# A change to a kernel

A Trainium2 kernel in raw Bass for eight cores. Each change is traced through the code before it is run; then its result is given, and at the end why.

## The inputs

From the reference program:

~~~python
D_MODEL = 1024
BATCH = 8
SEQ = 2048
DEPTH = 1
DEC_BATCH = 128
DEC_SEQ = 1
PAST_LEN = 16384
PAGE_SIZE = 128
D_CONV = D_MODEL
CONV_WIDTH = 31
D_POOL = D_MODEL
POOL_WINDOWS = (2, 4, 8, 16)
POOL_GROUPS = len(POOL_WINDOWS)
POOL_GW = D_POOL // POOL_GROUPS
POOL_MAX = 16
D_FF = ((8 * D_MODEL // 3 + 127) // 128) * 128
N_MOD = 9
D_IN = 2 * D_CONV + D_POOL + 2 * D_MODEL
DN_ALPHA = (2.0 * DEPTH) ** 0.25
DN_BETA = (8.0 * DEPTH) ** -0.25
FFN_RES = 0.5
LN_EPS = 1e-5
kernel_name = "gated_conv_pool_macaron_decoder_step"
def setup_inputs(seed: int = 0) -> dict:
    key = jax.random.key(seed)
    ks = jax.random.split(key, 32)
    f32 = jnp.float32
    def nrm(k, shape, scale):
        return jax.random.normal(k, shape, f32) * scale
    def gain(k, shape):
        return 1.0 + 0.05 * jax.random.normal(k, shape, f32)
    L = DEPTH
    return {
        "x_prompt": nrm(ks[0], (BATCH, SEQ, D_MODEL), 1.0),
        "x_sample": nrm(ks[1], (DEC_BATCH, DEC_SEQ, D_MODEL), 1.0),
        "state_conv": nrm(ks[2], (L, DEC_BATCH, CONV_WIDTH - 1, D_CONV), 0.5),
        "state_pool": nrm(ks[3], (L, DEC_BATCH, POOL_MAX - 1, D_POOL), 1.0),
        "c_prompt": nrm(ks[4], (BATCH, D_MODEL), 1.0),
        "c_sample": nrm(ks[5], (DEC_BATCH, D_MODEL), 1.0),
        "w_ada": nrm(ks[6], (L, D_MODEL, N_MOD * D_MODEL), 0.5 * D_MODEL ** -0.5),
        "b_ada": nrm(ks[7], (L, N_MOD * D_MODEL), 0.01),
        "ffn1_w_in": nrm(ks[8], (L, D_MODEL, 2 * D_FF), D_MODEL ** -0.5),
        "ffn1_w_out": nrm(ks[9], (L, D_FF, D_MODEL), DN_BETA * D_FF ** -0.5),
        "ln1_g": gain(ks[10], (L, D_MODEL)),
        "ln1_b": nrm(ks[11], (L, D_MODEL), 0.02),
        "w_in": nrm(ks[12], (L, D_MODEL, D_IN), D_MODEL ** -0.5),
        "conv_w": nrm(ks[13], (L, CONV_WIDTH, D_CONV), CONV_WIDTH ** -0.5),
        "conv_b": nrm(ks[14], (L, D_CONV), 0.02),
        "conv_ln_g": gain(ks[15], (L, D_CONV)),
        "conv_ln_b": nrm(ks[16], (L, D_CONV), 0.02),
        "w_conv_out": nrm(ks[17], (L, D_CONV, D_MODEL), D_CONV ** -0.5),
        "pool_w": nrm(ks[18], (L, POOL_GROUPS, POOL_GW, POOL_GW), POOL_GW ** -0.5),
        "pool_scale": 1.0 + 0.1 * jax.random.normal(ks[19], (L, D_POOL), f32),
        "w_pool_out": nrm(ks[20], (L, D_POOL, D_MODEL), D_POOL ** -0.5),
        "w_out": nrm(ks[21], (L, D_MODEL, D_MODEL), DN_BETA * D_MODEL ** -0.5),
        "ln2_g": gain(ks[22], (L, D_MODEL)),
        "ln2_b": nrm(ks[23], (L, D_MODEL), 0.02),
        "ffn2_w_in": nrm(ks[24], (L, D_MODEL, 2 * D_FF), D_MODEL ** -0.5),
        "ffn2_w_out": nrm(ks[25], (L, D_FF, D_MODEL), DN_BETA * D_FF ** -0.5),
        "ln3_g": gain(ks[26], (L, D_MODEL)),
        "ln3_b": nrm(ks[27], (L, D_MODEL), 0.02),
    }
~~~

## The kernel

This version passes the check below. Parts that the changes do not touch are left out, as marked.

~~~python
import numpy as np
from contextlib import ExitStack
import concourse.bass as bass
import concourse.mybir as mybir
from concourse.bass_utils import run_bass_kernel_spmd
F32 = mybir.dt.float32
BF16 = mybir.dt.bfloat16
AF = mybir.ActivationFunctionType
ALU = mybir.AluOpType
AX = mybir.AxisListType
D = 1024
KC = 8
DFF = 2816
FC = 22
NP = 1024
SW = 16
EPS = 1e-5
ALPHA = 2.0 ** 0.25
EPS_DN = EPS / (ALPHA * ALPHA)
POOL_W = (2, 4, 8, 16)
NSLOT = 4
SLOT = 4096
NQ = 4
NM = 256
NG = 32
ND = 9
GHAL = 8
UH = 6
UR = UH + NM
NTOEP = 7
FO = 4352
PV = {n: i for i, n in enumerate(
    ["ln1_g", "ln1_b", "ln2_g", "ln2_b", "ln3_g", "ln3_b", "conv_b", "cln_g", "cln_b", "pscale"])}
class Grp:
    def __init__(self, name, w, nb):
        self.name = name
        self.W = w
        self.NB = nb
        self.tiles = [(c, nb) for c in range(0, w, nb)]
        self.nt = len(self.tiles)
        self.s = w > NP
GA = Grp("a", 1044, 348)
GB = Grp("b", 1024, 512)
class Op:
    __slots__ = ("eng", "fn", "deps", "marked", "count", "dma_sem", "dma_val")
    def __init__(self, eng, fn, deps):
        self.eng = eng
        self.fn = fn
        self.deps = deps
        self.marked = False
        self.count = 0
        self.dma_sem = None
        self.dma_val = 0
def rect(x):
    if isinstance(x, tuple):
        return x
    es = 2 if x.dtype == BF16 else 4
    dims = x.ap
    row = dims[0][0]
    p0, f0 = divmod(x.offset, row)
    hi = f0 + 1
    for st, n in dims[1:]:
        hi += st * (n - 1)
    return (x.tensor.name, p0, p0 + dims[0][1], f0 * es, hi * es)
class Sched:
    ENGS = ("pe", "act", "dve", "pool", "sp")
    def __init__(self):
        self.ops = {e: [] for e in self.ENGS}
        self.rec = {}
        self.dma_counts = {}
        self.all_ops = []
    def add(self, eng, fn, reads=(), writes=(), dma_sem=None, n_dma=0):
        deps = []
        seen = set()
        op = Op(eng, fn, deps)
        def push(o):
            if id(o) not in seen:
                seen.add(id(o))
                deps.append(o)
        rr = [rect(x) for x in reads]
        ww = [rect(x) for x in writes]
        for n, p0, p1, b0, b1 in rr:
            for r in self.rec.get(n, ()):
                if r[5] and r[0] < p1 and p0 < r[1] and r[2] < b1 and b0 < r[3]:
                    push(r[4])
        for n, p0, p1, b0, b1 in ww:
            keep = []
            for r in self.rec.get(n, ()):
                if r[0] < p1 and p0 < r[1] and r[2] < b1 and b0 < r[3]:
                    push(r[4])
                    if p0 <= r[0] and r[1] <= p1 and b0 <= r[2] and r[3] <= b1:
                        continue
                keep.append(r)
            self.rec[n] = keep
        if dma_sem is not None:
            c = self.dma_counts.get(dma_sem, 0) + 16 * n_dma
            self.dma_counts[dma_sem] = c
            op.dma_sem = dma_sem
            op.dma_val = c
        for n, p0, p1, b0, b1 in rr:
            lst = self.rec.setdefault(n, [])
            if dma_sem is None:
                lst[:] = [r for r in lst if r[5] or r[4].eng != eng or r[4].dma_sem is not None
                          or (r[0], r[1], r[2], r[3]) != (p0, p1, b0, b1)]
            lst.append((p0, p1, b0, b1, op, False))
        for n, p0, p1, b0, b1 in ww:
            self.rec.setdefault(n, []).append((p0, p1, b0, b1, op, True))
        self.ops[eng].append(op)
        self.all_ops.append(op)
        return op
    def finalize(self):
        for op in self.all_ops:
            for d in op.deps:
                if d.dma_sem is None:
                    if d.eng == "pe" and op.eng == "pe":
                        continue
                    d.marked = True
        for e in self.ENGS:
            c = 0
            for op in self.ops[e]:
                if op.marked:
                    c += 1
                    op.count = c
    def emit(self, eng, handle, prog_sems, dma_sems):
        waited = {}
        for op in self.ops[eng]:
            need = {}
            for d in op.deps:
                if d.dma_sem is not None:
                    key, val, sem = ("dma", d.dma_sem), d.dma_val, dma_sems[d.dma_sem]
                else:
                    if d.eng == "pe" and eng == "pe":
                        continue
                    key, val, sem = ("eng", d.eng), d.count, prog_sems[d.eng]
                if waited.get(key, 0) < val:
                    waited[key] = val
                    need[key] = (sem, val)
            for sem, val in need.values():
                handle.wait_ge(sem, val)
            ins = op.fn(handle)
            if op.marked:
                ins.then_inc(prog_sems[eng], 1)
class Background:
    def __init__(self):
        self.gens = []
    def add(self, g):
        self.gens.append(g)
    def step(self, n=1):
        for _ in range(n):
            while self.gens:
                try:
                    next(self.gens[0])
                    break
                except StopIteration:
                    self.gens.pop(0)
    def drain(self):
        while self.gens:
            self.step()
def build_program():
    nc = bass.Bass("TRN2", target_bir_lowering=False)
    S = Sched()
    bg = Background()
    def din(name, shape):
        return nc.dram_tensor(name, list(shape), F32, kind="ExternalInput").ap()
    def dout(name, shape):
        return nc.dram_tensor(name, list(shape), F32, kind="ExternalOutput").ap()
    def dscr(name, shape, dt):
        return nc.dram_tensor(name, list(shape), dt, kind="Internal").ap()
    x_d = {"a": din("x_a", [KC, 128, GA.W]), "b": din("x_b", [KC, 128, GB.W])}
    sconv = din("sconv", [SW, 30, D])
    spool = din("spool", [SW, 15, D])
    sconvT = din("sconvT", [KC, 128, SW * 30])
    spoolT = din("spoolT", [KC, 128, SW * 15])
    c_all = din("c_all", [128, KC * 17])
    w_ada = din("w_ada", [18, 128, SLOT])
    ba_d = din("b_ada", [128, 72])
    pv_d = din("pvec", [128, 80])
    ffn_in_w = [din("ffn1_w_in", [11, 128, SLOT]), din("ffn2_w_in", [11, 128, SLOT])]
    ffn_out_w = [din("ffn1_w_out", [KC, 128, FC * 128]), din("ffn2_w_out", [KC, 128, FC * 128])]
    w_in = din("w_in", [10, 128, SLOT])
    w_co = din("w_conv_out", [2, 128, SLOT])
    w_po = din("w_pool_out", [2, 128, SLOT])
    w_o = din("w_out", [2, 128, SLOT])
    pool_w = din("pool_w", [128, 2048])
    cws_d = din("conv_ws", [128, KC * 31])
    cwv_d = din("conv_wv", [128, NG * 36])
    cpv_d = din("conv_pv", [128, 3 * NG])
    mask_d = din("mask", [128, 128])
    bo_d = din("bones", [128, 128])
    invc_d = din("invc", [128, 64])
    y_d = {"a": dout("y_a", [KC, 128, NP + SW]), "b": dout("y_b", [KC, 128, NP])}
    ncp_d = dout("ncp", [128, KC * 32])
    npp_d = dout("npp", [128, KC * NQ * UH])
    gls_d = dout("gls_o", [128, KC * SW])
    ups_d = dout("ups_o", [128, KC * SW])
    ncs_d = dout("ncs", [SW, 29, D])
    nps_d = dout("nps", [SW, 14, D])
    xr_d = {(n, i): dscr("xr%d%s" % (i, n), [KC, 128, g.W], F32)
            for n, g in (("a", GA), ("b", GB)) for i in (1, 2)}
    wp_dr = dscr("wp_dr", [2, 128, SLOT], BF16)
    tp_dr = dscr("tp_dr", [NG, 128, 36 * 32], BF16)
    es = ExitStack()
    with es:
        def sb(name, shape, dt=F32):
            return es.enter_context(nc.sbuf_tensor(name, list(shape), dt))
        ones_bf = sb("ones_bf", [128, 128], BF16)
        bones = sb("bones_sb", [128, 128], BF16)
        mask = sb("mask_sb", [128, 32, 4], BF16)
        cwv = sb("cwv", [128, NG, 36], BF16)
        cpv = sb("cpv", [128, 3, NG])
        pT = sb("pT", [128, 80])
        baT = sb("baT", [128, 72])
        cws = sb("cws", [128, KC, 31])
        modT = sb("modT", [128, 72, 17])
        cin = sb("cin", [128, KC, 17])
        cT = sb("cT", [128, KC, 17], BF16)
        invc = sb("invc_sb", [128, 4, 4, 4])
        epsT = sb("epsT", [128, 2])
        h_t = {"a": sb("hA", [128, KC, GA.W], BF16), "b": sb("hB", [128, KC, GB.W], BF16)}
        VB = sb("VB", [128, KC * GA.W])
        VS = sb("VS", [128, NG * (GHAL + NM)], BF16)
        ring = sb("ring", [128, NSLOT, SLOT], BF16)
        scr = [sb("scr0", [128, GA.W]), sb("scr1", [128, GA.W])]
        XS = sb("XS", [128, 3, GA.W])
        mean_sb = sb("mean_sb", [128, GA.W])
        rstd_sb = sb("rstd_sb", [128, GA.W])
        R = sb("R", [128, 22976], BF16)
        poolw = sb("poolw", [128, 4, 2, 256], BF16)
        ghalo = sb("ghalo", [128, NG, GHAL], BF16)
        uhalo = sb("uhalo", [128, KC, NQ, UH])
        gls = sb("gls", [128, KC, SW])
        ups = sb("ups", [128, KC, SW])
        ctx = sb("ctx", [128, KC, SW])
        mpv = sb("mpv", [128, KC, SW])
        csb = sb("csb", [128, KC, SW])
        sbf = sb("sbf", [128, KC, 2, SW], BF16)
        ncp_sb = sb("ncp_sb", [128, KC, NQ, 8])
        ts = sb("ts", [128, 6, SW])
        ps = es.enter_context(nc.psum_tensor("ps", [128, 8, 512], F32))
        def hid(g, j):
            return R[:, j * g.W:(j + 1) * g.W]
        pool3 = R[:, 0:8352]
        UPQ = R[:, 8352:8352 + 12576].bitcast(F32).rearrange("p (b q n) -> p b q n", b=6, q=NQ)
        glst = R[:, 20928:22976].rearrange("p (s n) -> p s n", s=2)
        scb = R[:, 20928:21952].rearrange("p (t a n) -> p t a n", t=2, a=2)
        slst = R[:, 18848:22944].rearrange("p (s g n) -> p s g n", s=4, g=4)
        GP = VS[:, :].rearrange("p (g n) -> p g n", n=GHAL + NM)
        tst = VS[:, 0:7 * 1152].rearrange("p (s n) -> p s n", n=1152)
        conv = VB[:, 0:8192].rearrange("p (g n) -> p g n", n=NM)
        sqc = [scr[i // 2][:, (i % 2) * 512:(i % 2) * 512 + 512] for i in range(4)]
        xs_bf = XS[:, :, :].rearrange("p s n -> p (s n)").bitcast(BF16)
        toep = [xs_bf[:, i * 1152:(i + 1) * 1152] for i in range(5)] + [
            poolw[:, :, :, :].rearrange("p a b n -> p (a b n)")[:, 0:1152], cwv[:, :, :].rearrange("p g n -> p (g n)")]
        def chunk(base, g, c):
            return base[:, c * g.W:(c + 1) * g.W]
        SEMS = {}
        def dma(eng, sem, pairs, reads, writes, **kw):
            SEMS.setdefault(sem, None)
            def fn(e):
                ins = None
                for (dst, src) in pairs:
                    ins = e.dma_start(out=dst, in_=src, **kw)
                    ins.then_inc(SEMS[sem], 16)
                return ins
            return S.add(eng, fn, reads=reads, writes=writes, dma_sem=sem, n_dma=len(pairs))
        def dk(name, i):
            return (name, 0, 1, i, i + 1)
        def aps(*xs):
            return [x for x in xs if not isinstance(x, (int, float))]
        def act(out, in_, func, bias=0.0, scale=1.0):
            S.add("act", lambda e: e.activation(out=out, in_=in_, func=func, bias=bias, scale=scale),
                  reads=[in_] + aps(bias, scale), writes=[out])
        def tt(out, in0, in1, op, eng="dve"):
            S.add(eng, lambda e: e.tensor_tensor(out=out, in0=in0, in1=in1, op=op), reads=[in0, in1], writes=[out])
        def stt(out, in0, scalar, in1, op0, op1):
            S.add("dve", lambda e: e.scalar_tensor_tensor(out=out, in0=in0, scalar=scalar, in1=in1, op0=op0, op1=op1),
                  reads=[in0, in1] + aps(scalar), writes=[out])
        def tsc(out, in0, s1, s2, op0, op1):
            S.add("dve", lambda e: e.tensor_scalar(out=out, in0=in0, scalar1=s1, scalar2=s2, op0=op0, op1=op1),
                  reads=[in0] + aps(s1, s2), writes=[out])
        def cpy(out, in_, eng="dve"):
            S.add(eng, lambda e: e.tensor_copy(out=out, in_=in_), reads=[in_], writes=[out])
        def mset(out, v, eng="dve"):
            S.add(eng, lambda e: e.memset(out, v), writes=[out])
        def pb(b, g):
            return ps[:, 3 * b:3 * b + g.nt, 0:g.NB]
        def pbs(b):
            return ps[:, 3 * b + 2, 328:344]
        def P3(ap, g):
            return ap.rearrange("p (t n) -> p t n", n=g.NB)
        def mm(outs, lhs, rhs, nk, order=None, mid=None):
            order = list(range(nk)) if order is None else list(order)
            for i, k in enumerate(order):
                lt, rt = lhs(k), rhs(k)
                if mid is not None and i == nk // 2:
                    mid()
                def fn(e, i=i, lt=lt, rt=rt):
                    ins = None
                    for o, c0, n in outs:
                        ins = e.matmul(o, lt, rt[:, c0:c0 + n], start=(i == 0), stop=(i == nk - 1))
                    return ins
                S.add("pe", fn, reads=[lt] + [rt[:, c0:c0 + n] for _, c0, n in outs], writes=[o for o, _, _ in outs])
        def bank(b, g):
            return [(ps[:, 3 * b + i, 0:n], c0, n) for i, (c0, n) in enumerate(g.tiles)]
        rctr = [0]
        def wblock(src, n=SLOT, key=()):
            s = rctr[0] % NSLOT
            rctr[0] += 1
            m = (n // 256) * 128
            for h, (a, z) in enumerate(((0, m), (m, n))):
                dst = ring[:, s, a:z]
                dma("pool", "w%d%d" % (s, h), [(dst, src[:, a:z])], list(key), [dst], max_dma_last_dim=8192)
            return s
        def sl(s, kn, cw):
            return ring[:, s, 0:kn * cw].rearrange("p (k n) -> p k n", n=cw)
        def modp(m, c):
            return modT[:, m * 8 + c, 0:1]
        def mods(m, c):
            return modT[:, m * 8 + c, 1:17]
        def pv(name, c):
            i = PV[name] * 8 + c
            return pT[:, i:i + 1]
        class Feed:
            def __init__(self, g, src, name, order, c0=0, n=None, slots=None, sem="xi"):
                n = g.W if n is None else n
                self.args = (g, src, name, order, c0, n, sem)
                self.slots = [XS[:, i, 0:n] for i in range(3)] if slots is None else slots
                self.at = 0
                self.got = {}
            def load(self):
                g, src, name, order, c0, n, sem = self.args
                if self.at < len(order):
                    i = self.at % len(self.slots)
                    oc = order[self.at]
                    ap = self.slots[i]
                    dma("sp", sem + str(i), [(ap, src[oc][:, c0:c0 + n])], [dk(name, oc)], [ap])
                    self.got[oc] = ap
                    self.at += 1
            def fill(self):
                while self.at < len(self.slots):
                    self.load()
        gate_f = {2: 0.5 / ALPHA, 5: 0.5 / ALPHA, 8: 0.5 / ALPHA}
        def ada_block(i):
            s = wblock(w_ada[i])
            bank = 6 + (i % 2)
            v = sl(s, KC, 512)
            def fn(e):
                ins = None
                for m in range(4):
                    for k in range(KC):
                        ins = e.matmul(ps[:, bank, m * 17:(m + 1) * 17], v[:, k, m * 128:(m + 1) * 128], cT[:, k, :],
                                       start=(k == 0), stop=(k == KC - 1))
                return ins
            S.add("pe", fn, reads=[ring[:, s, :], cT[:, :, :]], writes=[ps[:, bank, 0:68]])
            pieces = [(2 * i, 2, 0), (8 + 2 * i, 2, 34)] if i < 4 else [(4 * i, 4, 0)]
            for idx, n, o in pieces:
                src = ps[:, bank, o:o + n * 17].rearrange("p (m t) -> p m t", t=17)
                dst = modT[:, idx:idx + n, :]
                bb = baT[:, idx:idx + n].unsqueeze(2).to_broadcast([128, n, 17])
                m = idx // 8
                if m in (1, 4, 7):
                    stt(dst, src, 1.0, bb, ALU.add, ALU.add)
                elif m in gate_f:
                    stt(dst, src, gate_f[m], bb, ALU.mult, ALU.add)
                else:
                    tt(dst, src, bb, ALU.add)
        def h_main(g, c, src, mb, eng):
            hh = h_t[g.name]
            if eng == "dve":
                tsc(hh[:, c, 0:NP], src[:, 0:NP], modp(mb + 1, c), modp(mb, c), ALU.mult, ALU.add)
            else:
                act(hh[:, c, 0:NP], src[:, 0:NP], AF.Identity, bias=modp(mb, c), scale=modp(mb + 1, c))
        def h_samp(g, c, src, mb):
            if g.s:
                hh = h_t[g.name]
                t = ts[:, 4 + c % 2, :]
                tt(t, src[:, NP:NP + SW], mods(mb + 1, c), ALU.mult)
                tt(hh[:, c, NP:NP + SW], t, mods(mb, c), ALU.add)
        def setup():
            dma("sp", "s_c", [(cin[:, :, :], c_all.rearrange("p (c t) -> p c t", t=17))], [], [cin[:, :, :]])
            dma("sp", "s_p", [(baT[:, :], ba_d[:, :]), (pT[:, :], pv_d[:, :])], [], [baT[:, :], pT[:, :]])
            for i in range(4):
                o = VB[:, 2 * i * GA.W:(2 * i + 2) * GA.W].rearrange("p (c n) -> p c n", c=2)
                dma("sp", "s_x%d" % i, [(o, x_d["a"][2 * i:2 * i + 2].rearrange("c p n -> p c n"))], [], [o])
            mset(ones_bf[:, :], 1.0 / D)
            mset(epsT[:, 0:1], EPS)
            mset(epsT[:, 1:2], EPS_DN)
            mset(h_t["a"][:, :, NP + SW:GA.W], 0.0)
            act(cT[:, :, :], cin[:, :, :], AF.Silu)
            for m, f in gate_f.items():
                b = baT[:, m * 8:(m + 1) * 8]
                S.add("dve", lambda e, b=b, f=f: e.tensor_scalar_mul(out=b, in0=b, scalar1=f), reads=[b], writes=[b])
            for i in range(4):
                ada_block(i)
                for c in (2 * i, 2 * i + 1):
                    h_main(GA, c, chunk(VB, GA, c), 0, "dve")
                    h_samp(GA, c, chunk(VB, GA, c), 0)
        def consts_early():
            dma("pool", "s_w", [(mask[:, :, :], mask_d.rearrange("p (c q) -> p c q", q=4)),
                                (cwv[:, :, :], cwv_d.rearrange("p (g n) -> p g n", n=36))],
                [], [mask[:, :, :], cwv[:, :, :]])
            dma("sp", "s_k", [(cws[:, :, :], cws_d.rearrange("p (c k) -> p c k", k=31)),
                              (cpv[:, :, :], cpv_d.rearrange("p (r g) -> p r g", g=NG)),
                              (invc[:, :, :, :], invc_d.rearrange("p (g q m) -> p g q m", g=4, q=4))],
                [], [cws[:, :, :], cpv[:, :, :], invc[:, :, :, :]])
        def consts_late():
            dma("pool", "s_v", [(bones[:, :], bo_d[:, :])], [], [bones[:, :]])
        def build_toep(gi):
            o = tst[:, gi % 7, :]
            tt(o.rearrange("p (d c q) -> p d c q", d=ND, q=4), mask[:, :, :].unsqueeze(1).to_broadcast([128, ND, 32, 4]),
               cwv[:, gi, :].rearrange("p (d q) -> p d q", q=4).unsqueeze(2).to_broadcast([128, ND, 32, 4]), ALU.mult)
            dma("sp", "tw%d" % (gi % 7), [(tp_dr[gi], o)], [o], [dk("tp_dr", gi)])
        def gen_h0b():
            f = Feed(GB, x_d["b"], "x_b", list(range(KC)), slots=[XS[:, 0, 0:GB.W], XS[:, 1, 0:GB.W]])
            f.fill()
            for c in range(KC):
                h_main(GB, c, f.got[c], 0, "act")
                f.load()
                yield
        def sample_loads(src, n):
            o = VS[:, 0:2 * KC * n].bitcast(F32).rearrange("p (c n) -> p c n", n=n)
            dma("sp", "sx%d" % n, [(o, src.rearrange("c p n -> p c n"))], [], [o])
            return o
        def sample_conv_state(buf, c):
            a3 = buf[:, c, :].rearrange("p (s k) -> p s k", k=30)
            w = cws[:, c, 0:30].unsqueeze(1).to_broadcast([128, SW, 30])
            tt(a3, a3, w, ALU.mult)
            o = ctx[:, c, :]
            S.add("dve", lambda e: e.tensor_reduce(out=o, in_=a3, axis=AX.X, op=ALU.add), reads=[a3], writes=[o])
            b = pv("conv_b", c)
            S.add("dve", lambda e: e.tensor_scalar_add(out=o, in0=o, scalar1=b), reads=[o, b], writes=[o])
        def sample_pool_state(buf, c):
            w = POOL_W[c // 2]
            a3 = buf[:, c, :].rearrange("p (s k) -> p s k", k=15)[:, :, 16 - w:15]
            o = mpv[:, c, :]
            S.add("dve", lambda e: e.tensor_reduce(out=o, in_=a3, axis=AX.X, op=ALU.add), reads=[a3], writes=[o])
            if w > 2:
                S.add("dve", lambda e: e.tensor_scalar_mul(out=o, in0=o, scalar1=1.0 / w), reads=[o], writes=[o])
        def fold_loads():
            o = VS[:, FO:FO + SLOT].bitcast(F32)
            dma("sp", "s_pw", [(o, pool_w[:, :])], [], [o])
        def fold_scale():
            o = VS[:, FO:FO + SLOT].bitcast(F32)
            for i in range(8):
                f = 0.5 if i < 2 else 1.0
                tsc(poolw[:, i // 2, i % 2, :], o[:, i * 256:(i + 1) * 256], pv("pscale", i), f, ALU.mult, ALU.mult)
        def fold_src(half):
            o = 0 if half else FO
            return VS[:, o:o + SLOT]
        def fold_weight(half):
            dma("pool", "s_wp%d" % half, [(fold_src(half), w_po[half])], [], [fold_src(half)], max_dma_last_dim=8192)
# ... lines 452 to 457 left out
            def fn(e):
                ins = None
                for j in range(2):
                    ins = e.matmul(bk, poolw[:, gi, j, ic * 128:(ic + 1) * 128], wsrc[:, 2 * gi + j, :], start=(j == 0), stop=(j == 1))
                return ins
# ... lines 463 to 465 left out
        def shift_state():
            dma("sp", "sshift", [(ncs_d[:, :, :], sconv[:, 1:30, :]), (nps_d[:, :, :], spool[:, 1:15, :])], [], [])
# ... lines 468 to 481 left out
        def lnsum(g, i, r0, n):
            hh = h_t[g.name]
            return hh[:, 2 + 2 * i:4 + 2 * i, :].rearrange("p c n -> p (c n)").bitcast(F32)[:, r0:r0 + n]
# ... lines 485 to 509 left out
            def later():
                if first:
                    held_first[0] = (v, sq)
                    return
                for i, a in ((0, v), (1, sq)):
                    acc = lnsum(g, i, r0, n)
                    src = held_first[0][i] if held_first[0] is not None else acc
                    dst = hh[:, i, r0:r0 + n] if last else acc
                    tt(dst, src, a, ALU.add)
                held_first[0] = None
# ... lines 520 to 524 left out
        def flush_sums():
            while pend:
                pend.pop(0)()
        def ffn_out(g, f, gm, get, hook, mid=None):
            for oc in range(KC):
                s = wblock(ffn_out_w[f][oc], FC * 128)
                v = sl(s, FC, 128)
                b = oc % 2
                mm(bank(b, g), lambda k, v=v: v[:, k, :], lambda k: hid(g, k), FC, mid=mid and (lambda: mid(oc)))
                resid(g, pb(b, g), pbs(b), oc, gm, get(oc))
                hook(oc)
        def feeder(feed):
            def get(oc):
                ap = feed.got[oc]
                if oc > 0:
                    feed.load()
                return ap
            return get
        def ln_stats(g, c0, n):
            hh = h_t[g.name]
            a, b = hh[:, 0, c0:c0 + n], hh[:, 1, c0:c0 + n]
            p6, p7 = ps[:, 6, 0:n], ps[:, 7, 0:n]
            def st(e):
                e.matmul(p6, ones_bf[:, :], a, start=True, stop=True)
                return e.matmul(p7, ones_bf[:, :], b, start=True, stop=True)
            S.add("pe", st, reads=[a, b, ones_bf[:, :]], writes=[p6, p7])
            finish_stats(p6, p7, mean_sb[:, c0:c0 + n], rstd_sb[:, c0:c0 + n])
        def finish_stats(p6, p7, ms, rs_):
            act(ms, p6, AF.Copy)
            act(rs_, p6, AF.Square)
            tt(rs_, p7, rs_, ALU.subtract)
        def rstd_of(rs_, i):
            act(rs_, rs_, AF.Ln, bias=epsT[:, i:i + 1])
            act(rs_, rs_, AF.Exp, scale=-0.5)
# ... lines 559 to 591 left out
        def pieces(b, g, c0, c1):
            out = []
            while c0 < c1:
                t, o = divmod(c0, g.NB)
                n = min(c1 - c0, g.NB - o)
                out.append((ps[:, 3 * b + t, o:o + n], c0, n))
                c0 += n
            return out
        UORD = (6, 0, 4, 2, 7, 1, 5, 3)
        def wpk(h):
            return ("wp_dr", 0, 1, 8 * h, 8 * h + 8)
        def mixer(g, x1name, x1src):
# ... lines 604 to 606 left out
            def pooled(c):
                return pool3[:, c * g.W:(c + 1) * g.W]
            def siluln(c):
                return chunk(VS, g, c)
            def merged(c):
                return pool3[:, c * g.W:(c + 1) * g.W]
            mset(GP[:, :, 0:GHAL], 0.0) if first else cpy(GP[:, :, 0:GHAL], ghalo[:, :, :])
            def glu_move(c):
                st = glst[:, c % 2, :]
                pairs = [(GP[:, 4 * c + i, GHAL:], st[32 * i:32 * i + 32, :].rearrange("c (q m) -> c q m", q=NQ)) for i in range(4)]
                dma("sp", "gr%d" % (c % 2), pairs, [st], [GP[:, 4 * c:4 * c + 4, GHAL:]])
            def tload(gi):
                if gi < NG:
                    o = toep[gi % NTOEP]
                    dma("sp", "tl%d" % (gi % NTOEP), [(o, tp_dr[gi])], [dk("tp_dr", gi)], [o])
# ... lines 622 to 653 left out
                def cmm(e):
                    ins = None
                    for t in range(2):
                        gi = 2 * u + t
                        for d in range(ND):
                            ins = e.matmul(ps[:, bk, t * NM:(t + 1) * NM], toep[gi % NTOEP][:, d * 128:(d + 1) * 128],
                                           GP[:, gi, GHAL - d:GHAL - d + NM], start=(d == 0), stop=(d == ND - 1))
                    return ins
# ... lines 662 to 682 left out
            for i, c in enumerate(UORD):
# ... lines 684 to 690 left out
                U, P, Q = UPQ[:, 3 * b], UPQ[:, 3 * b + 1], UPQ[:, 3 * b + 2]
# ... lines 692 to 736 left out
            def gate_mm(oc, s):
                v = sl(s, KC, 512)
                cc = oc % 4
                mm(bank(0, g), lambda k: v[:, k, cc * 128:(cc + 1) * 128], hrhs, KC)
                act(P3(scr[oc % 2][:, 0:g.W], g), pb(0, g), AF.Tanh, scale=0.5)
            def conv_stats(e):
                ins = None
                for t in range(2):
                    ins = e.matmul(ps[:, 6, :], bones[:, :], scb[:, t].rearrange("p a n -> p (a n)"), start=(t == 0), stop=(t == 1))
                return ins
            ms, rsd = mean_sb[:, 512:512 + NM], rstd_sb[:, 512:512 + NM]
            def conv_norm():
                S.add("pe", conv_stats, reads=[scb[:, :, :, :], bones[:, :]], writes=[ps[:, 6, :]])
                finish_stats(ps[:, 6, 0:NM], ps[:, 6, NM:512], ms, rsd)
                rstd_of(rsd, 0)
# ... lines 752 to 779 left out
                def fn(e):
                    ins = None
                    for c in range(KC):
                        ins = e.matmul(so, ones_bf[:, :], sbf[:, c].rearrange("p a n -> p (a n)"), start=(c == 0), stop=(c == KC - 1))
                    return ins
# ... lines 785 to 850 left out
            def stat_mm(c):
                def fn(e):
                    e.matmul(p6, ones_bf[:, :], hh[:, c, c0:c0 + n], start=(c == 0), stop=(c == KC - 1))
                    return e.matmul(p7, ones_bf[:, :], h_t["a"][:, c, c0:c0 + n], start=(c == 0), stop=(c == KC - 1))
                S.add("pe", fn, reads=[hh[:, c, c0:c0 + n], h_t["a"][:, c, c0:c0 + n], ones_bf[:, :]], writes=[p6, p7])
# ... lines 856 to 887 left out
        def hook_f1in_a(j):
            if j == 1:
                consts_early()
            if j >= 2 and j % 2 == 0 and j <= 12:
                ada_block(4 + (j - 2) // 2)
            if j in (15, 19):
                ada_block(10 + (j - 15) // 4)
            if j >= 6:
                build_toep(2 * (j - 6))
                build_toep(2 * (j - 6) + 1)
            if j == 20:
                consts_late()
        ffn_in(GA, 0, hook_f1in_a)
        h0b = gen_h0b()
        def hook_f1out_a(oc):
            next(h0b, None)
            if oc == 0:
                next(h0b, None)
            if oc in (1, 4):
                ada_block(12 + oc // 4)
# ... lines 908 to 930 left out
        def hook_f1out_b(oc):
            if oc == 2:
                fold_weight(1)
            if oc:
                fold_step(2 * oc)
                fold_step(2 * oc + 1)
        def mid_f1out_b(oc):
            if oc == 1:
                fold_step(0)
                fold_step(1)
# ... lines 941 to 951 left out
        def hook_f2in_a(j):
            bg.step(1)
            if j in (4, 9):
                ada_block(16 + j // 9)
            if j == 16:
                shift_state()
# ... lines 958 to 967 left out
        prog_sems = {k: es.enter_context(nc.semaphore("prog_" + k)) for k in Sched.ENGS}
        for n in list(SEMS):
            SEMS[n] = es.enter_context(nc.semaphore("d_" + n))
        with nc.Block() as block:
            @block.tensor
            def _(e):
                S.emit("pe", e, prog_sems, SEMS)
            @block.scalar
            def _(e):
                S.emit("act", e, prog_sems, SEMS)
            @block.vector
            def _(e):
                S.emit("dve", e, prog_sems, SEMS)
            @block.gpsimd
            def _(e):
                S.emit("pool", e, prog_sems, SEMS)
            @block.sync
            def _(e):
                S.emit("sp", e, prog_sems, SEMS)
                for n, total in S.dma_counts.items():
                    e.wait_ge(SEMS[n], total)
    return nc
_NC_CACHE = {}
def _consts():
    mask = np.zeros((128, 32, 4), np.float32)
    bones = np.zeros((128, 128), np.float32)
    for p in range(128):
        mask[p, p // 4, :] = 1.0
        bones[p, p % 4::4] = 1.0 / D
    invc = np.zeros((128, 4, 4, 4), np.float32)
    for g, w in enumerate(POOL_W):
        for q in range(4):
            for m in range(4):
                invc[:, g, q, m] = 1.0 / min(w, 4 * m + q + 1)
    return mask.reshape(128, 128), bones, invc.reshape(128, 64)
def _tile_w(w, cw):
    k, n = w.shape
    return np.ascontiguousarray(w.reshape(k // 128, 128, n // cw, cw).transpose(2, 1, 0, 3).reshape(n // cw, 128, (k // 128) * cw))
def _tile_ffn(w):
    a = w.reshape(KC, 128, 2, 11, 256).transpose(3, 1, 0, 2, 4)
    return np.ascontiguousarray(a.reshape(11, 128, SLOT))
def _fm(v):
    return np.ascontiguousarray(v.reshape(-1, 128).T)
def make_in_maps(x_prompt, x_sample, state_conv, state_pool, c_prompt, c_sample,
# ... lines 1012 to 1020 left out
    V = np.zeros((32, 4, NG, ND, 4), np.float32)
# ... lines 1022 to 1069 left out
def kernel(**inputs):
# ... lines 1071 to 1075 left out
    R = res.results
# ... lines 1077 to 1095 left out
~~~

## The check

Each version is built for the chip and then run in the instruction-level simulator with its race detector on. The run must end, and the outputs must be finite and agree with the reference within bounds. A version can fail by a data race, a semaphore race, a deadlock, NaN or inf, wrong values, a read of memory that it has not written, or a refusal by the build. The simulator fills memory that was never written with NaN and refuses most reads of bytes that still belong to an earlier tile.

## Change 1, to the kernel above

~~~diff
--- before.py
+++ after.py
@@ -228,6 +228,7 @@
         poolw = sb("poolw", [128, 4, 2, 256], BF16)
         ghalo = sb("ghalo", [128, NG, GHAL], BF16)
         uhalo = sb("uhalo", [128, KC, NQ, UH])
+        xtra = sb("xtra", [128, 2304], BF16)
         gls = sb("gls", [128, KC, SW])
         ups = sb("ups", [128, KC, SW])
         ctx = sb("ctx", [128, KC, SW])
~~~

### Trace

1. The diff has one hunk. After `uhalo = sb("uhalo", ...)` it adds `xtra = sb("xtra", [128, 2304], BF16)`. That is one SBUF tensor of 2304 × 2 = 4608 bytes per partition. It touches no PSUM bank, semaphore, DRAM tensor, loop, index or instruction.

2. Who reads or writes `xtra`? The printed lines never name it again. The `toep` list still takes its last two slots from `poolw` and `cwv`, and `NTOEP = 7` is unchanged. The `Sched` records are keyed by `x.tensor.name`, so `xtra` adds no record, dependency or wait. No read of unwritten bytes can come from it, and this suspicion closes on `toep = [... for i in range(5)] + [poolw..., cwv...]`.

3. Does the name or lifetime collide with anything? `"xtra"` differs from every printed `sb` name. `sb` enters the tensor on the `ExitStack` named `es`, which stays open through the `with nc.Block()` body. The space is therefore held together with all the other tensors, and none of it can be reused.

4. Does it fit? Bytes per partition for each tensor follow, with a running sum.
 - `ones_bf` 256, `bones` 256, `mask` 256: 768.
 - `cwv` 32·36·2 = 2304: 3072. `cpv` 384: 3456. `pT` 320: 3776. `baT` 288: 4064.
 - `cws` 992: 5056. `modT` 72·17·4 = 4896: 9952. `cin` 544: 10496. `cT` 272: 10768.
 - `invc` 256: 11024. `epsT` 8: 11032.
 - `hA` 8·1044·2 = 16704: 27736. `hB` 16384: 44120.
 - `VB` 8·1044·4 = 33408: 77528. `VS` 32·264·2 = 16896: 94424.
 - `ring` 4·4096·2 = 32768: 127192. `scr0` and `scr1` 8352: 135544.
 - `XS` 3·1044·4 = 12528: 148072. `mean_sb` and `rstd_sb` 4176 each: 156424.
 - `R` 22976·2 = 45952: 202376. `poolw` 4096: 206472.
 - `ghalo` 512: 206984. `uhalo` 8·4·6·4 = 768: 207752.
 - `gls`, `ups`, `ctx`, `mpv`, `csb`, `sbf` at 512 each = 3072: 210824.
 - `ncp_sb` 1024: 211848. `ts` 384: 212232.

5. What is the limit? The Trainium skill, on its SBUF page, gives 224 KiB active per partition on trn2 and a 16 KiB reservation for DMA-descriptor scratch, which leaves about 208 KiB. In bytes that is 229376 − 16384 = 212992. The earlier version needs 212232 and leaves 760 bytes, which agrees with its building. This kernel issues Pool-queue DMAs through `wblock`, so the descriptor rings in that scratch are in use.

6. With `xtra` the sum is 212232 + 4608 = 216840. That exceeds 212992 by 3848 bytes. Could alignment padding change the finding? Padding only adds bytes; rounding `epsT` up to 32, for instance, gives 24 more. Could an omitted range hold a smaller declaration? The whole block of `sb(...)` calls is printed, and a further hidden one would only raise the total.

7. Could the views hide a saving? `hid`, `pool3`, `UPQ`, `glst`, `scb`, `slst`, `GP`, `tst`, `conv`, `sqc` and `xs_bf` are slices of tensors already counted, and they allocate nothing. The hunk shrinks no tensor: `XS`, `poolw`, `cwv` and `ring` keep their shapes. Nothing offsets the 4608 bytes.

8. Could the allocation succeed by using the 16 KiB scratch? With the whole 229376 bytes open, 216840 would fit. That would need the reservation to be absent, while the skill page states the carveout and `bass.Bass("TRN2", target_bir_lowering=False)` shows no option that reduces it. The previous sizing, 760 bytes under the reserved limit, matches an allocator that keeps the carveout.

9. Operand legality: `xtra` has 128 partitions and two dimensions, so its shape is legal. No instruction takes it as an operand, so no engine rule applies. Races, waits and values stay as in the passing version, because the instruction streams are identical.

10. Weighing: the only fault found is space, and it is met while the tensors are being allocated, before any instruction exists. It depends on no schedule. The remaining doubt is the exact size of the reserved scratch. The forecast is that the build refuses the kernel because SBUF is short by 3848 bytes per partition.

Verdict before the run: the build refuses it (chance of passing: 4 in 100).

### Result

The version was refused by the build.

~~~text
AssertionError: ran out of SBUF while allocating tensor gls (dt.float32[128, 8, 16]); need 512B, have 352B (base=228992, top=229344)
  line 1073, in kernel: _NC_CACHE["nc"] = build_program()
  line 232, in build_program: gls = sb("gls", [128, KC, SW])
  line 205, in sb: return es.enter_context(nc.sbuf_tensor(name, list(shape), dt))
~~~

## Trying a fix

Steps 4 to 6 found this fault. In the message, `gls` needs 512B and has 352B, between base=228992 and top=229344. From that base, the 4480 bytes of `gls` through `ts` end at 233472, 4128 too far. A repair must free that much; `poolw` in `xtra` and `cin` in `scr0` free 4640.

~~~diff
--- before.py
+++ after.py
@@ -213,5 +213,4 @@
         cws = sb("cws", [128, KC, 31])
         modT = sb("modT", [128, 72, 17])
-        cin = sb("cin", [128, KC, 17])
         cT = sb("cT", [128, KC, 17], BF16)
         invc = sb("invc_sb", [128, 4, 4, 4])
@@ -222,12 +221,13 @@
         ring = sb("ring", [128, NSLOT, SLOT], BF16)
         scr = [sb("scr0", [128, GA.W]), sb("scr1", [128, GA.W])]
+        cin = scr[0][:, 0:KC * 17].rearrange("p (c t) -> p c t", t=17)
         XS = sb("XS", [128, 3, GA.W])
         mean_sb = sb("mean_sb", [128, GA.W])
         rstd_sb = sb("rstd_sb", [128, GA.W])
         R = sb("R", [128, 22976], BF16)
-        poolw = sb("poolw", [128, 4, 2, 256], BF16)
+        xtra = sb("xtra", [128, 2304], BF16)
+        poolw = xtra[:, 0:2048].rearrange("p (a b n) -> p a b n", a=4, b=2)
         ghalo = sb("ghalo", [128, NG, GHAL], BF16)
         uhalo = sb("uhalo", [128, KC, NQ, UH])
-        xtra = sb("xtra", [128, 2304], BF16)
         gls = sb("gls", [128, KC, SW])
         ups = sb("ups", [128, KC, SW])
@@ -252,5 +252,5 @@
         xs_bf = XS[:, :, :].rearrange("p s n -> p (s n)").bitcast(BF16)
         toep = [xs_bf[:, i * 1152:(i + 1) * 1152] for i in range(5)] + [
-            poolw[:, :, :, :].rearrange("p a b n -> p (a b n)")[:, 0:1152], cwv[:, :, :].rearrange("p g n -> p (g n)")]
+            xtra[:, 0:1152], xtra[:, 1152:2304]]
         def chunk(base, g, c):
             return base[:, c * g.W:(c + 1) * g.W]
~~~

The allocations should end at 233472 − 4096 − 544 = 228832, 512 bytes below 229344. `xtra` keeps its 2304 columns and serves as two Toeplitz slots, whose first already recycled `poolw`. `cin` is dead after the `Silu` in `setup`, and `Sched` orders overlaps by tensor name. The new risk is a left-out line that still reads `poolw` after slot 6 is loaded, or uses `cin` late; both look unlikely. Chance of passing: 93 in 100.

The patched version passed the check.

The run confirms that every tensor now fits and that the shared storage passes the check; the patched version was not run on a chip. It cures the fault. `xtra` keeps its 2304 columns but replaces `poolw`'s own storage, so slot 6 now overlaps `poolw`, and `cin` shares `scr0`. That left-out lines allow this was a guess. The two moves were not tested apart.

## Why change 1 failed

Each allocation must fit between the message's base and top, and `es` holds every `sb` tensor until the program is built, so sizes add up whether or not a tensor is used. The SBUF page's 16 KiB scratch counts too, as do about 248 bytes of likely alignment and small reservations. Before the change, the set ended at 228864, and 480 free bytes protected it.

On a chip. The build refuses this version, so no program exists and nothing reaches a chip.

The trace in hindsight. The forecast was right, and steps 4 to 6 decided it: the printed tensor sizes recount correctly to 212232. Three numbers built on them are false. Step 5's "leaves 760 bytes" should be 480, and step 8's "760 bytes under the reserved limit" repeats the error. Step 10's "short by 3848 bytes" should be 4128; step 6's 3848 is the right difference for the sizes it counts, but it is not the real shortfall. The 280-byte gap is 248 bytes not counted below `gls` and a top that lies 32 bytes below 229376. Step 6 named padding but put a figure only on `epsT`. The open doubt in steps 8 and 10 about the scratch is settled: the message's base fits only with the 16 KiB carveout in place. Step 7 holds for the views as printed; the patched version saves space by turning two counted tensors into views.

To carry over. When a change adds or widens an SBUF tensor held for the whole kernel, sum all live tensors in bytes per partition, add the 16 KiB scratch, and allow a few hundred bytes for padding and small reservations before trusting a thin margin, even if nothing uses the tensor.
